# Conditioned block with gated recurrence, token mixers and product-key expert layer

A Trainium2 kernel in Tile, and a series of changes to it. Each change is traced through the code, then its result is given.

Python generators such as `g_even`, `g_routed`, `g_dense` and `g_gather` trace the instructions, and `run` interleaves them by estimated engine time and by keys in `ready`. Tiles 2 to 5 go through a dense pass over the expert tables in split F16, while tiles 0, 1, 6, 7 and `NT` fetch single expert rows by indirect DMA: `u_items` reduces them on VectorE and `v_items` accumulates them on TensorE in `pv`. Every pool tag has a fixed number of slots; a tile takes a slot at its first write and returns it after its last access, and data dependencies are tracked by the framework. PSUM holds the rotating tag "f", one slot for `ptc`, and one each for `acc0` and `acc1`. Layer norms use `bn_stats`, `bn_aggr` and a bit-trick reciprocal square root refined by Newton steps in `rstd_of`.

## The inputs

The reference program's inputs, by name, type and shape:

~~~text
x_prompt: float32 [1, 1024, 1024]
x_sample: float32 [8, 4, 1024]
state_mlstm_C: float32 [1, 8, 4, 128, 128]
state_mlstm_n: float32 [1, 8, 4, 128]
state_mlstm_m: float32 [1, 8, 4]
state_pool: float32 [1, 8, 15, 256]
c_prompt: float32 [1, 1024]
c_sample: float32 [8, 1024]
w_ada: float32 [1, 1024, 6144]
b_ada: float32 [1, 6144]
w_in: float32 [1, 1024, 2824]
b_gate: float32 [1, 8]
mh_g: float32 [1, 512]
sgu_g: float32 [1, 256]
sgu_b: float32 [1, 256]
w_s: float32 [1, 4, 128, 128]
b_s: float32 [1, 4, 128]
w_pool: float32 [1, 4, 64, 64]
pool_scale: float32 [1, 256]
w_o: float32 [1, 1024, 1024]
ln1_g: float32 [1, 1024]
ln1_b: float32 [1, 1024]
w_pq: float32 [1, 1024, 2048]
peer_keys: float32 [1, 8, 2, 128, 128]
peer_u: float32 [1, 16384, 1024]
peer_v: float32 [1, 16384, 1024]
ln2_g: float32 [1, 1024]
ln2_b: float32 [1, 1024]
~~~

## The kernel

This version passes the check below. Parts that the changes do not touch are left out, as marked.

~~~python
from contextlib import ExitStack
import concourse.bass as bass
import concourse.tile as tile
from concourse import mybir
from concourse._compat import with_exitstack
F32 = mybir.dt.float32
F16 = mybir.dt.float16
BF16 = mybir.dt.bfloat16
I32 = mybir.dt.int32
U32 = mybir.dt.uint32
U16 = mybir.dt.uint16
AF = mybir.ActivationFunctionType
ALU = mybir.AluOpType
AX = mybir.AxisListType
P = 128
D = 1024
KD = D // P
NT = 8
NS = 32
NB = 8
H = 4
DH = 128
EPS = 1e-5
ALPHA = 2.0 ** 0.25
FAR = 1.0e4
LOW = -3.0e38
BUFS = {"ws": 3, "x": 2, "s": 6, "h": 8, "w": 3, "t": 4, D: 1, D // 2: 2}
LAG = 4
AHEAD = {}
AHEAD_U, AHEAD_V, AHEAD_F = 0, 0, 4000
PHASES = (
    (None, {"g_main": 1.0, "g_even": 0.7, "g_odd": 0.7, "g_mixed": 0.5, "g_routed": 0.5, "g_gather": 0.7}),
    (("routed", 0), {"g_main": 1.0, "g_even": 0.6, "g_odd": 0.6, "g_mixed": 0.6, "g_routed": 0.6, "g_gather": 0.5}),
    ("build", {"g_gates": 0.7, "g_even": 0.5, "g_odd": 0.5, "g_mixed": 0.5, "g_routed": 0.5, "g_gather": 0.7}),
    ("late", {"g_gather": 0.8}),
)
NROW = 7
MB = 2.78
GATHERED = (0, 1, 6, 7, NT)
DENSE = (2, 3, 4, 5)
PASSES = [0, 1], [2, 3, 4, 5, 6, 7, 8]
FRONT = [0, 1], [2, 3], [4, 5], [6]
BACK = [7, NT],
ND = len(DENSE) * P
TB = 32
BB = 16
NL = 6
GROUP = 4
SW, SU, SV, SG_, SC = 2.0 ** 8, 2.0 ** 8, 2.0 ** 6, 2.0 ** 12, 0.25
CANDS = [(j, 16 // (j + 1)) for j in range(16)]
NCAND = sum(n for _, n in CANDS)
def _cand_blocks():
    blocks, o, j = [], 0, 0
    while j < 16:
        w = 16 // (j + 1)
        n = 1
        while j + n < 16 and 16 // (j + n + 1) == w:
            n += 1
        blocks.append((j, n, w, o))
        o += n * w
        j += n
    return blocks
@with_exitstack
def kernel_body(ctx: ExitStack, tc: tile.TileContext, A, O):
    nc = tc.nc
    mm, tr = nc.tensor.matmul, nc.tensor.transpose
    V, S = nc.vector, nc.scalar
    small = ctx.enter_context(tc.tile_pool(name="small", bufs=1))
    dram = ctx.enter_context(tc.tile_pool(name="dram", bufs=1, space=bass.MemoryType.DRAM))
    psum = ctx.enter_context(tc.tile_pool(name="psum", bufs=1, space=bass.MemoryType.PSUM))
    class Scope:
        def __init__(self, name, side=None):
            self.cm = tc.tile_pool(name=name, bufs=1, side=side)
            self.pool = self.cm.__enter__()
        def close(self):
            self.cm.__exit__(None, None, None)
        def tile(self, name, shape, dtype=F32, bufs=1, tag=None):
            return self.pool.tile(list(shape), dtype, name=name, tag=tag or name, bufs=bufs)
    cur = {"front": Scope("front"), "proj": Scope("proj"), "rows": Scope("rows", "right")}
    def fin(name, n=D):
        if "fin" in cur:
            return cur["fin"].tile(name, (P, n), F32, BUFS[n], f"fin{n}")
        return xslab(name, (P, n)) if n == D else stream(name, (P, n))
    def run(*parts):
        busy = [0.0, 0.0, 0.0]
        parts = [[0.0, i, g, None] for i, g in enumerate(parts)]
        now = 0.0
        late = False
        while parts:
            if "late" in ready and not late:
                late = True
                now = max(busy)
                for x in parts:
                    x[0] = now
            p = min(x for x in parts if x[3] is None or x[3] in ready)
            if p[3] is not None:
                p[0], p[3] = max(p[0], now), None
            now = p[0]
            ahead = AHEAD.get(p[2].__name__, 0)
            tc.cur_priority -= ahead
            c = next(p[2], "end")
            tc.cur_priority += ahead
            if c == "end":
                parts.remove(p)
            elif c[0] == "wait":
                p[3] = c[1]
            else:
                end = now
                for e in range(3):
                    if c[e]:
                        busy[e] = max(busy[e], now) + c[e]
                        end = max(end, busy[e])
                p[0] += (end - now) * next(w for k, w in reversed(PHASES) if k is None or k in ready).get(p[2].__name__, 1.0)
    def xslab(name, shape=(P, D), dtype=F32):
        return cur["front"].tile(name, shape, dtype, BUFS["x"], "x")
    def slab(name, shape=(P, D), dtype=F32):
        return cur["front"].tile(name, shape, dtype, BUFS["s"], "s")
    def stream(name, shape=(P, D)):
        return cur["front"].tile(name, shape, F32, BUFS["ws"], "ws")
    def half(name, shape=(P, 528), dtype=F32):
        return cur["front"].tile(name, shape, dtype, BUFS["h"], "h")
    W = {}
    def bank(name, shape=(P, 512)):
        return psum.tile(list(shape), F32, name=name, tag="f", bufs=5)
    def keep(name, shape, dtype=F32, bufs=1):
        return small.tile(list(shape), dtype, name=name, tag=name, bufs=bufs)
    def work(name, shape, dtype=F32, bufs=1):
        return cur["front"].tile(name, shape, dtype, bufs)
    def load(name, src, dtype=F32, alloc=None):
        t = (alloc or work)(name, src.shape, dtype)
        nc.sync.dma_start(t, src)
        return t
    ada_d = dram.tile([9, 6 * D], F32, name="ada_d")
    ycat_d = dram.tile([NT + 1, P, KD, P], F32, name="ycat_d")
    G_d = dram.tile([ND // TB, P, P, TB], F32, name="G_d")
    qkvo_d = dram.tile([NT + 1, P, 4, 512], F32, name="qkvo_d")
    xd_d = dram.tile([len(DENSE), P, 2, KD, P], F16, name="xd_d")
    x1_d = dram.tile([NT + 1, P, D], F32, name="x1_d")
    x2_d = dram.tile([NT + 1, P, D], F32, name="x2_d")
    SH2, G1, SC2, G2 = 2048, 3072, 4096, 5120
    cT = half("cT", (P, KD, 32))
    nc.sync.dma_start(cT, A["cT"])
    ident = load("ident", A["ident"], alloc=keep)
    ce = half("ce", (P, KD, 32))
    S.activation(ce, cT, AF.Exp, scale=-1.0)
    V.tensor_scalar(ce, ce, 1.0, None, op0=ALU.add)
    V.reciprocal(ce, ce)
    V.tensor_mul(cT, cT, ce)
    adaT = work("adaT", [P, 4, 4, 9])
    GB = keep("GB", [P, 2, KD])
    held = {}
    def g_ada(bi):
        cols = [c0 + e for c0 in ((0, 1024), (3072, 2048), (4096, 5120))[bi] for e in (0, 512)]
        ps = bank("ps_ada")
        ab = held[bi] = stream("adab", (P, 512))
        for q in range(4):
            nc.sync.dma_start(ab[32 * q:32 * q + 32, :], A["b_ada"][0:1, cols[q]:cols[q] + 512].to_broadcast([32, 512]))
        if bi == 2:
            gb = stream("ln1", (P, 2, 512))
            for e, nm in enumerate(("ln1_g", "ln1_b")):
                for q in range(2):
                    nc.sync.dma_start(gb[32 * q:32 * q + 32, e, :], A[nm][0:1, q * 512:q * 512 + 512].to_broadcast([32, 512]))
        for k in range(KD):
            w = []
            for j in range(2):
                s = slab("wada")
                nc.sync.dma_start(s, A["w_ada"][k * P:(k + 1) * P, cols[2 * j]:cols[2 * j] + 1024])
                w.append(s)
            for q in range(4):
                mm(ps[32 * q:32 * q + 32, :], lhsT=cT[:, k, :], rhs=w[q // 2][:, (q % 2) * 512:(q % 2) * 512 + 512],
                   start=(k == 0), stop=(k == KD - 1), skip_group_check=True)
            yield 1.2, 0, 1.05 * MB
        V.tensor_add(ab, ps, ab)
        def by_channel(b):
            pt = bank("ps_adaT", (P, 4, P))
            for j in range(4):
                tr(pt[:, j, :], b[:, j * P:(j + 1) * P], ident)
            return pt
        if bi == 0:
            V.tensor_scalar(ab[64:128, :], ab[64:128, :], 1.0, None, op0=ALU.add)
            S.activation(adaT, by_channel(ab).rearrange("p j (q c) -> p j q c", q=4)[:, :, :, 0:9], AF.Copy)
        elif bi == 2:
            sc, sh = ab[0:64, :], held[1][0:64, :]
            V.tensor_scalar(sc, sc, 1.0, None, op0=ALU.add)
            V.tensor_mul(gb[0:64, 1, :], gb[0:64, 1, :], sc)
            V.tensor_add(sh, sh, gb[0:64, 1, :])
            V.tensor_mul(sc, sc, gb[0:64, 0, :])
            for e, b in enumerate((ab, held[1])):
                pt = by_channel(b)
                for q in range(2):
                    V.tensor_copy(GB[:, e, 4 * q:4 * q + 4], pt[:, :, 32 * q])
                for q in range(4):
                    c0 = (2 - e) * 2048 + q * 512
# ... lines 194 to 197 left out
    def load_block(c0, w=512, split=True):
        kk = 2048 // w
        r = [[], []] if split else [[]]
        for i in range(0, KD, kk):
            if not split:
                u = cur["proj"].tile("w", (P, kk, w), F32, BUFS["w"])
# ... lines 204 to 206 left out
            u = cur["proj"].tile("w", (P, 2, kk, w), F16, BUFS["w"])
# ... lines 208 to 214 left out
            for e in range(2):
                r[e] += [u[:, e, k, :] for k in range(kk)]
        return r
    def product(out, t, w, cs=None):
        n = NS if t == NT else P
        ps = ((0, 0),) if len(w) == 1 else ((0, 0), (0, 1), (1, 0))
        for i, (a, b) in enumerate(ps):
            for k in range(KD):
                x = X_[t][a][:, k, :n]
                y = w[b][k] if cs is None else w[b][k][:, cs]
                mm(out, lhsT=x if cs is None else y, rhs=y if cs is None else x, start=(i + k == 0),
                   stop=(i == len(ps) - 1 and k == KD - 1))
    C = {}
    def load_consts():
        W["g"] = load("w_g", A["w_g"])
        for nm in ("bgT", "cmask", "cmask_s", "id4", "mhgT", "mneg_s", "keep_s", "bmask_s"):
            C[nm] = load(nm, A[nm])
        ones = C["ones"] = work("ones4", [4, P])
        V.memset(ones, 1.0)
        o1 = C["ones1"] = work("ones1", [P, 1])
        V.memset(o1, 1.0)
        V.memset(Cst, 0.0)
    def load_mix_consts():
        mt = cur["proj"].tile
        C["band"] = load("band", A["band0"], alloc=mt)
        for nm in ("bandp", "band_s", "bandb_s", "psT", "wpool", "wsT", "wsT_s"):
            C[nm] = load(nm, A[nm], alloc=mt)
        for nm in ("sgu_g", "sgu_b"):
            C[nm] = mt(nm, [P, 256])
            nc.sync.dma_start(C[nm], A[nm].to_broadcast([P, 256]))
        for nm, n in (("wsT", P), ("wsT_s", NS)):
            nc.gpsimd.affine_select(out=C[nm], in_=C[nm], pattern=[[0, 4], [1, n]], compare_op=ALU.is_ge, fill=0.0,
                                    base=0, channel_multiplier=-1)
        for nm, n in (("bs", P), ("bs_s", NS)):
            b = C[nm] = mt(nm, [P, 2, n])
            for e in range(2):
                for c in range(2):
                    nc.sync.dma_start(b[64 * e:64 * e + 64, c, :], A[nm][2 * c + e:2 * c + e + 1, :].to_broadcast([64, n]))
    Cst = work("Cst", [P, H, 132])
    m_prev = {}
    pin = {}
    Y_ = {}
    top = {}
    ready = set()
    X_ = {}
    def modulated(t):
        n = NS if t == NT else P
        X = xslab("X", (P, KD, n))
        if t < NT:
            nc.sync.dma_start(X, A["xT"][t])
            for k in range(KD):
                S.activation(X[:, k, :], X[:, k, :], AF.Identity, scale=adaT[:, k % 4, 2 + k // 4, 0:1],
                             bias=adaT[:, k % 4, k // 4, 0:1])
        else:
            nc.sync.dma_start(X, A["xT_s"])
            for k in range(KD):
                x3 = X[:, k, :].rearrange("p (b i) -> p b i", b=NB)
                for a, op in ((1, ALU.mult), (0, ALU.add)):
                    V.tensor_tensor(out=x3, in0=x3,
                                    in1=adaT[:, k % 4, 2 * a + k // 4, 1:9].unsqueeze(2).to_broadcast([P, NB, 4]), op=op)
        pg = bank("pg", (P, 8))
        for k in range(KD):
            mm(pg[:n, :], lhsT=X[:, k, :n], rhs=W["g"][:, k, :], start=(k == 0), stop=(k == KD - 1))
        S.activation(gates[:n, t, :], pg[:n, :], AF.Copy)
        X_[t] = [X]
        if t not in PASSES[0]:
            d = cur["proj"].tile(f"X{t}", (P, 2, KD, n), F16)
            X_[t] = [d[:, 0], d[:, 1]]
            S.activation(d[:, 0], X, AF.Copy)
            V.tensor_sub(d[:, 1], X, d[:, 0])
    def rstd_of(mv, n, g, eps=EPS):
        v = mv[:n, :, 1]
        ve = keep("ve", [P, 4], bufs=2)[:n, :g]
        y = keep("vy", [P, 4], bufs=2)[:n, :g]
        y2 = keep("vy2", [P, 4], bufs=2)[:n, :g]
        V.tensor_scalar(ve, v, eps, None, op0=ALU.add)
        V.tensor_scalar(y.bitcast(I32), ve.bitcast(I32), 1, None, op0=ALU.arith_shift_right)
        V.tensor_scalar(y.bitcast(I32), y.bitcast(I32), -1.0, float(0x5F3759DF), op0=ALU.mult, op1=ALU.add)
        for i in range(3):
            V.tensor_mul(y2, y, y)
            V.tensor_mul(y2, y2, ve)
            V.tensor_scalar(y2, y2, -0.5, 1.5, op0=ALU.mult, op1=ALU.add)
            V.tensor_mul(v if i == 2 else y, y, y2)
    def heads(a):
        return a.rearrange("p (h c) -> p h c", h=H)
    def g_proj(t, j, w):
        n = NS if t == NT else P
        f = 1.0 if t in PASSES[0] else 1.0 / SW
        d = half("QKVO"[j]) if t == 0 else cur["proj"].tile("out", (P, 512), F32, 2)
        b = bank("pj")
        dh, bh = heads(d[:, 0:512]), heads(b)
        if j < 2:
            for h in range(H):
                product(bh[:, h, :n], t, w, slice(h * P, h * P + P))
            S.activation(dh[:, :, :n], bh[:, :, :n], AF.Copy, scale=f * DH ** -0.5 if j == 0 else f)
        else:
            product(b[:n], t, w)
            if j == 2 and t == 0:
                d4 = heads(d)
                V.memset(d4[:, :, 128:129], 1.0)
                S.activation(d4[:, :, 0:128], bh, AF.Copy)
            elif j == 2:
                S.activation(d[:n], b[:n], AF.Copy, scale=f)
            else:
                d3 = d[:n, 0:512]
                S.activation(d3, b[:n], AF.Exp, scale=-f)
                S.activation(d3, d3, AF.Ln, bias=1.0)
                S.activation(d3, d3, AF.Exp, scale=-1.0)
        if t == 0:
            held[j, "qkvo"] = d
        elif j < 2:
            nc.sync.dma_start(heads(qkvo_d[t, :, j, :])[:, :, :n], dh[:, :, :n])
        else:
            nc.sync.dma_start(qkvo_d[t, :n, j, :], d[:n])
        if j == 3:
            ready.add(("proj", t))
        yield 6.9 if t in PASSES[0] else 5.2, 0, 0.25 * MB
    gates = work("gates", [P, NT + 1, 8])
    def g_rec(t):
        if t > 0:
            yield from wait(("state", t - 1))
        yield from wait(("proj", t))
        smp = t == NT
        n = NS if smp else P
        nb = NB if smp else 1
        L = n // nb
        if t == 0:
            qT, kT, VT, SG = (held.pop((j, "qkvo")) for j in range(4))
            VT = heads(VT)
        else:
            qT, kT, VT = half("Q"), half("K"), half("VT", (P, H, 132))
            for j, d in enumerate((qT, kT)):
                nc.sync.dma_start(heads(d[:, 0:512])[:, :, :n], heads(qkvo_d[t, :, j, :])[:, :, :n])
            V.memset(VT[:n, :, 128:129], 1.0)
            nc.sync.dma_start(VT[:n, :, 0:128], heads(qkvo_d[t, :n, 2, :]))
        qT, kT = (heads(d[:, 0:512]) for d in (qT, kT))
        yield 0, 0, 0.75 * MB
        gt = gates[:, t, :]
        pgT = bank("pgT", (4, 2, P))
        for e in range(2):
            tr(pgT[:, e, :n], gt[:n, 4 * e:4 * e + 4], ident[:n, :n])
        R = work("rows", [4, 6, P], bufs=1)
        ri, lf, rb, ra, rm, t0 = (R[:, i, :n] for i in range(6))
        RT = work("rowsT", [4, 4, P], bufs=1)
        S.activation(ri, pgT[:, 0, :n], AF.Identity, bias=C["bgT"][:, 0:1])
# ... lines 360 to 409 left out
        TT = work("TT", [P, 4, 4], bufs=2)
# ... lines 411 to 414 left out
        WP = half("WP", (P, H, P))
# ... lines 416 to 429 left out
        KW = half("KW", (P, 512))
# ... lines 431 to 433 left out
        HN = half("HN", (P, H, 132))
# ... lines 435 to 469 left out
        if t > 0:
            SG = half("SG")
            nc.sync.dma_start(SG[:n, 0:512], qkvo_d[t, :n, 3, :])
        SG = SG[:n, 0:512]
# ... lines 474 to 493 left out
        Y = y_tile(t, 0)
# ... lines 495 to 500 left out
    def y_tile(t, h):
        if t == 0:
            if t not in Y_:
                Y_[t] = slab("Y", (P, KD, P))
            return Y_[t][:, 4 * h:4 * h + 4, :]
        return half("YA", (P, 4, P)) if h == 0 else heads(cur["proj"].tile("out", (P, 512), F32, 2))
    def y_done(t, h, Y):
        n = NS if t == NT else P
        if t > 0:
            nc.sync.dma_start(ycat_d[t, :, 4 * h:4 * h + 4, :n], Y[:, :, :n])
        ready.add(("y", t, h))
    def g_mixers(t, wvp, wu):
# ... lines 513 to 521 left out
        VN = mt("VN", [P, 4, 64])
# ... lines 523 to 541 left out
        US = mt("US", [P, 2, P])
# ... lines 543 to 567 left out
        PL = mt("PL", [P, 2, P])
        S.activation(PL[:, :, :n], pp[:, :, :n], AF.Copy)
        yield 1.0, 0, 0
        Y = y_tile(t, 1)
# ... lines 572 to 587 left out
    def g_state_s(qT, KW, VT, TT, HN, dg):
# ... lines 589 to 597 left out
        for h in range(H):
            CT = xslab("CT_s", (P, NB, P))
# ... lines 600 to 638 left out
    def bc_row(name, col, t, alloc=slab, n=D):
        s = alloc(name)
        if t < NT:
            nc.sync.dma_start(s[:, 0:n], ada_d[0:1, col:col + n].to_broadcast([P, n]))
        else:
            for i in range(4):
                nc.sync.dma_start(s[i:NS:4, 0:n], ada_d[1:9, col:col + n])
        return s
    def par_row(name, c):
        s = fin(name, c.stop - c.start)
        nc.sync.dma_start(s, A[name][:, c].to_broadcast([P, c.stop - c.start]))
        return s
    blocks = _cand_blocks()
    rk = half("rank", (P, 2, 256))
# ... lines 653 to 657 left out
    def ln_rows(z, n):
        st = keep("st", [P, 4, 6], bufs=2)
        mv = keep("mv", [P, 4, 2], bufs=2)
        for e in range(2):
            V.bn_stats(st[:n, e, :], z[:n, e * 512:e * 512 + 512])
        V.bn_aggr(mv[:n, 0, :], st[:n, 0:2, :])
        rstd_of(mv[:, 0:1, :], n, 1)
        V.tensor_scalar(z[:n], z[:n], mv[:n, 0, 0:1], mv[:n, 0, 1:2], op0=ALU.subtract, op1=ALU.mult)
    def g_mix(ts):
# ... lines 667 to 690 left out
        for t in ts:
# ... lines 692 to 699 left out
            if t < NT:
                x2T = X2[t] = slab("x2T", (P, KD, P))
                for e in range(2):
                    pt = bank("pt", (P, 4, P))
                    for j in range(4):
                        k = 4 * e + j
                        tr(pt[:, j, :], z[t][:, k * P:(k + 1) * P], ident)
                        S.activation(x2T[:, k, :], pt[:, j, :], AF.Identity, scale=GB[:, 0, k:k + 1], bias=GB[:, 1, k:k + 1])
                yield 1.8, 0, 0
            if t in DENSE:
# ... lines 710 to 716 left out
            if t == NT:
                x2T = X2[t] = slab("x2T", (P, KD, P))
                for e in range(2):
                    pt = bank("pt", (P, 4, P))
                    for j in range(4):
                        k = 4 * e + j
                        tr(pt[:, j, :n], z[t][:n, k * P:(k + 1) * P], ident[:n, :n])
                    S.activation(x2T[:, 4 * e:4 * e + 4, :n], pt[:, :, :n], AF.Copy)
                yield 1.8, 0, 0
    def g_route(ts, early=False):
# ... lines 727 to 770 left out
    def g_choice(ts, early=False):
        for t in ts:
# ... lines 773 to 776 left out
            G = top[t][2][:, 1]
# ... lines 778 to 784 left out
    def g_select(t, n, h0, nh):
        TV, TI, rt = top[t]
        a0, a1 = 2 * h0, 2 * (h0 + nh)
        CA = work("CA", [P, 4, NCAND])[:n]
# ... lines 789 to 798 left out
        TF = work("TF", [P, 8, 16], F16)[:n]
        DI = work("DI", [P, 8, 16], F16)[:n]
# ... lines 801 to 803 left out
        PR = slab("PR", (P, 8, 16, 16), F16)[:n]
        S.activation(PR, DI.unsqueeze(3).to_broadcast([n, 8, 16, 16]), AF.Copy)
        yield 0, 1.7, 0
        PV = work("PV", [P, 4, 16])[:n]
        PI = work("PI", [P, 4, 16], U32)[:n]
# ... lines 809 to 816 left out
        IF, G = rt[:n, 0, h0:h0 + nh], rt[:n, 1, h0:h0 + nh]
        V.tensor_tensor(out=G, in0=PV, in1=PV[:, :, 0:1].to_broadcast([n, nh, 16]), op=ALU.subtract)
        PF = work("PF", [P, 2, 4, 16], F16)[:n]
        WK = slab("WK", (P, 2, 4, 16, 16), F16)[:n]
        GE, OF = WK[:, 0], WK[:, 1]
        steps = lambda e: rank[:n, e].unsqueeze(1).to_broadcast([n, nh, 16, 16])
        over = lambda a: a.unsqueeze(2).to_broadcast([n, nh, 16, 16])
        def total(X):
            for k in (8, 4, 2, 1):
                V.tensor_add(X[:, :, 0:k, :], X[:, :, 0:k, :], X[:, :, k:2 * k, :])
# ... lines 827 to 858 left out
    def g_x_split(i, t):
        x2T = X2[t]
        d = slab("xs", (P, 2, KD, P), F16)
        S.activation(d[:, 0], x2T, AF.Copy, scale=scale[:, 0:1])
        V.scalar_tensor_tensor(out=d[:, 1], in0=x2T, scalar=scale[:, 0:1], in1=d[:, 0], op0=ALU.mult, op1=ALU.subtract)
        nc.sync.dma_start(xd_d[i], d)
        yield 0, 1.2, 0.5 * MB
    def g_weights(i, t):
        sc = cur["build"]
        if "rep" not in C:
            C["rep"] = sc.tile("rep", [P, P, BB], F16)
            V.tensor_copy(C["rep"], iota16.unsqueeze(2).to_broadcast([P, P, BB]))
        IF, G = (top[t][2][:, e].rearrange("p h j -> p (h j)") for e in range(2))
        pt = bank("ptg", (P, 2, P))
        tr(pt[:, 0, :], IF, ident)
        tr(pt[:, 1, :], G, ident)
        ix = sc.tile("ix", [P, 2, P], I32)
        V.tensor_copy(ix[:, 0, :], pt[:, 0, :])
        V.tensor_scalar(ix[:, 1, :], ix[:, 0, :], P - 1, None, op0=ALU.bitwise_and)
        V.tensor_scalar(ix[:, 0, :], ix[:, 0, :], 7, None, op0=ALU.arith_shift_right)
        fx = sc.tile("fx", [P, 4, P], F16, 2)
        fl = sc.tile("fl", [P, P], F32, 2)
        V.tensor_copy(fx[:, 0:2, :], ix)
        V.tensor_scalar(fx[:, 2, :], pt[:, 1, :], SG_, None, op0=ALU.mult)
        V.scalar_tensor_tensor(out=fx[:, 3, :], in0=pt[:, 1, :], scalar=SG_, in1=fx[:, 2, :], op0=ALU.mult,
                               op1=ALU.subtract)
        V.tensor_copy(fl, fx[:, 3, :])
        yield 0.4, 1.0, 0
        for b in range(P // BB):
            ab = sc.tile("ab", [P, 3, P, BB], F16, 2)
            f = [fx[:, j, b * BB:b * BB + BB].unsqueeze(1).to_broadcast([P, P, BB]) for j in range(4)]
            eq = sc.tile("eq", [P, P, BB], F16)
# ... lines 891 to 896 left out
            if b * BB % TB == 0:
                gs = [sc.tile("gs", [P, 64, TB], F32, 3) for _ in range(2)]
# ... lines 899 to 910 left out
    def g_dense(sc):
        nch = P
        npair = GROUP // 2
        U, US, GL, PS, COEF, VR, VS, ACC, PO = ({} for _ in range(9))
        xd = sc.tile("xd", [P, len(DENSE), 2, KD, P], F16)
        nc.sync.dma_start(xd, xd_d.rearrange("i p a k t -> p i a k t"))
        for i in range(len(DENSE)):
            ACC[i] = sc.tile(f"acc{i}", [P, D])
        def ld_g(q):
            if q < nch // 4:
                w = GL[q] = sc.tile("g8", [P, ND // TB, 4, TB], F32, 2)
                nc.sync.dma_start(w, G_d[:, :, 4 * q:4 * q + 4, :].rearrange("b p c t -> p b c t"))
        def ld_u(n):
            if n < nch:
                U[n] = sc.tile("u", [P, KD, P], F32, 2)
                nc.sync.dma_start(U[n], A["peer_uT"][n])
        def sp_u(n):
            if n < nch:
                u = U.pop(n)
                us = US[n] = sc.tile("us", [P, 2, KD, P], F16, 2)
                S.activation(us[:, 0], u, AF.Copy, scale=SU)
                V.scalar_tensor_tensor(out=us[:, 1], in0=u, scalar=SU, in1=us[:, 0], op0=ALU.mult, op1=ALU.subtract)
        pv3 = A["peer_v"].rearrange("(a b) d -> a b d", b=P)
        def ld_v(x):
            if x < 2 * npair * (nch // GROUP):
                g, e, q = x // (2 * npair), x // npair % 2, x % npair
                VR[x] = sc.tile("v", [P, 2, 512], F32, 2)
                c0 = g * GROUP + 2 * q
                nc.sync.dma_start(VR[x], pv3[:, c0:c0 + 2, e * 512:e * 512 + 512])
        def sp_v(x):
            if x in VR:
                v = VR.pop(x)
                vs = VS[x] = sc.tile("vs", [P, 2, 2, 512], F16, 2 * npair)
                S.activation(vs[:, 0], v, AF.Copy, scale=SV)
                V.scalar_tensor_tensor(out=vs[:, 1], in0=v, scalar=SV, in1=vs[:, 0], op0=ALU.mult, op1=ALU.subtract)
        def mm_s(n):
            us = US.pop(n)
            ps = PS[n] = bank("psd", (P, len(DENSE), P))
            m = 0
            for a, b in ((0, 0), (0, 1), (1, 0)):
                for k in range(KD):
                    mm(ps, lhsT=us[:, a, k, :], rhs=xd[:, :, b, k, :], start=(m == 0), stop=(m == 23))
                    m += 1
        def coef(n):
            ps = PS.pop(n).rearrange("p i t -> p (i t)")
            t = sc.tile("act", [P, ND], F32, 2)
            S.activation(t, ps, AF.Gelu, scale=scale[:, 1:2])
            t3 = t.rearrange("p (b t) -> p b t", t=TB)
            V.scalar_tensor_tensor(out=t3, in0=t3, scalar=scale[:, 2:3], in1=GL[n // 4][:, :, n % 4, :], op0=ALU.mult,
                                   op1=ALU.mult)
            if n % 2 == 0:
                COEF[n // 2] = sc.tile("coef", [P, 2, 2, ND], F16, 2 * npair)
            d = COEF[n // 2][:, n % 2]
            S.activation(d[:, 0, :], t, AF.Copy)
            V.tensor_sub(d[:, 1, :], t, d[:, 0, :])
        def out(g, e, i):
            po = PO[g, e, i] = bank("po")
            m = 0
            for c in range(GROUP):
                d = COEF[(g * GROUP + c) // 2][:, c % 2]
                vs = VS[(2 * g + e) * npair + c // 2]
                for a, b in ((0, 0), (0, 1), (1, 0)):
                    mm(po, lhsT=d[:, a, i * P:(i + 1) * P], rhs=vs[:, b, c % 2, :], start=(m == 0), stop=(m == 3 * GROUP - 1))
                    m += 1
        def acc(g, e, i):
            po = PO.pop((g, e, i))
            a = ACC[i][:, e * 512:e * 512 + 512]
            if g == 0:
                V.tensor_scalar(a, po, scale[:, 3:4], None, op0=ALU.mult)
            else:
                V.scalar_tensor_tensor(out=a, in0=po, scalar=scale[:, 3:4], in1=a, op0=ALU.mult, op1=ALU.add)
        def ready_end():
            for i, t in enumerate(DENSE):
                E[i] = cur["fin"].tile(f"e{i}", (P, D))
                nc.sync.dma_start(E[i], x1_d[t])
                yield
            for i in range(len(DENSE)):
                alpha_x1(E[i], P)
                yield
        def end(i):
            z = ACC[i]
            V.tensor_mul(z, z, R["g2"])
            V.tensor_add(z, z, E[i])
            ln_rows(z, P)
            V.tensor_mul(z, z, R["ln2_g"])
            V.tensor_add(z, z, R["ln2_b"])
            nc.sync.dma_start(O["y_p"][DENSE[i] * P:(DENSE[i] + 1) * P, :], z)
        E = {}
# ... lines 999 to 1029 left out
                out(*op[1:])
            if j >= len(ops) - 8 or (op[-1] % 2 and (op[0] == "o" or n < GROUP)):
                sp_v(nv)
                ld_v(nv + 2)
                nv += 1
            if j > len(ops) - 60 and j % 3 == 0:
                next(more, None)
            last = op
            yield (5.15, 1.77 + 2.2, 3.7) if op[0] == "s" else (2.58, 0.66, 0)
        acc(*last[1:])
        end(last[3])
        yield 0, 5, 0
    fold = load("fold", A["fold"], alloc=keep)
    it32 = half("iota128", (P, P))
    nc.sync.dma_start(it32, A["iota128"])
    iota16 = keep("iota16", [P, P], F16)
    V.tensor_copy(iota16, it32)
    delta = keep("delta", [P, 32, 32], BF16)
    nc.gpsimd.memset(delta, 0.0)
    nc.gpsimd.affine_select(out=delta, in_=delta, pattern=[[1, 32], [-1, 32]], compare_op=ALU.not_equal, fill=1.0, base=0,
                            channel_multiplier=0)
    coef = {}
    def gather(table, idx):
        s = cur["rows"].tile("row", (P, D), F32, NROW)
        nc.gpsimd.indirect_dma_start(out=s[:], out_offset=None, in_=A[table],
                                     in_offset=bass.IndirectOffsetOnAxis(ap=idx, axis=0))
        return s
    def u_items(t):
        smp = t == NT
        n = NS if smp else P
        IF, G = (top[t][2][:, e].rearrange("p h j -> p (h j)") for e in range(2))
        x2 = cur["rows"].tile("x2u", [P, D])
        ii = keep("ii", [P, P], I32, bufs=2)
        sv = keep("sv", [P, P], bufs=2)
        if smp:
            fr = keep("fr", [P, NS])
            for q in range(4):
                nc.sync.dma_start(x2[32 * q:32 * q + 32, :], x2_d[t, :NS, :])
                nc.sync.dma_start(fr[32 * q:32 * q + 32, :], IF[:NS, 32 * q:32 * q + 32])
            V.tensor_copy(ii[:, :NS], fr)
        else:
            nc.sync.dma_start(x2, x2_d[t])
        def step(k):
            if not smp and k % 16 == 0:
                V.tensor_copy(ii[:, k:k + 16], IF[:, k:k + 16])
            s = gather("peer_u", ii[:, k:k + 1])
            def use():
                V.tensor_tensor_reduce(out=s, in0=s, in1=x2, scale=1.0, scalar=0.0, op0=ALU.mult, op1=ALU.add,
                                       accum_out=sv[:, k:k + 1])
            return use
        for k in range(NS if smp else P):
            yield lambda k=k: step(k)
        def finish():
            if smp:
                s2 = keep("s2", [NS, P])
                for q in range(4):
                    nc.sync.dma_start(s2[:, 32 * q:32 * q + 32], sv[32 * q:32 * q + 32, :NS])
                a = s2
            else:
                a = sv
            S.activation(a[:n], a[:n], AF.Gelu)
            V.tensor_mul(a[:n], a[:n], G[:n])
            pt = psum.tile([P, 2, P], F32, name="ptc", tag="g", bufs=1)
            tr(pt[:, 0, :n], a[:n], ident[:n, :n])
            tr(pt[:, 1, :n], IF[:n], ident[:n, :n])
            cT_ = keep("cT_", [P, P], bufs=2)
            iT = keep("iT", [P, P], I32, bufs=2)
            V.tensor_copy(cT_[:, :n], pt[:, 0, :n])
            V.tensor_copy(iT[:, :n], pt[:, 1, :n])
            coef[t] = (cT_, iT)
        yield finish
    def v_items(t):
        smp = t == NT
        cT_, iT = coef[t]
        pv = [psum.tile([P, 512], F32, name=f"acc{e}", tag=f"acc{e}", bufs=1) for e in range(2)]
        nj = 8 if smp else 32
        hold = {}
        for j in range(nj):
            for q in range(4):
                def step(j=j, q=q):
                    if j % 2 == 0 and q == 0:
                        ce_ = hold["c"] = cur["rows"].tile("cexp", [P, 2, 4, 32], F32, 2)
                        if smp:
                            cv = cT_[:, 4 * j:4 * j + 8].rearrange("p (j q) -> p j q", q=4)
                            dv = delta[:, 4 * j:4 * j + 8, :].rearrange("p (j q) c -> p j q c", q=4)
                        else:
                            cv = cT_.rearrange("p (q j) -> p j q", q=4)[:, j:j + 2, :]
                            dv = delta[:, j:j + 2, :].unsqueeze(2).to_broadcast([P, 2, 4, 32])
                        V.tensor_tensor(out=ce_, in0=cv.unsqueeze(3).to_broadcast([P, 2, 4, 32]), in1=dv, op=ALU.mult)
                    tok = 4 * j + q if smp else 32 * q + j
                    s = gather("peer_v", iT[:, tok:tok + 1])
                    l = hold["c"][:, j % 2, q, :]
                    def use():
                        for e in range(2):
                            mm(pv[e][32 * q:32 * q + 32, :], lhsT=l, rhs=s[:, e * 512:e * 512 + 512], start=(j == 0),
                               stop=(j == nj - 1), skip_group_check=True)
                    return use
                yield step
        def finish():
            src = pv
            if smp:
                src = []
                if R:
                    f = cur["fin"].tile("zf", (P, D))
                    fs = [f[:, 0:512], f[:, 512:1024]]
                else:
                    fs = [fin("fsum", 512) for _ in range(2)]
                for e in range(2):
                    V.tensor_copy(fs[e], pv[e])
                yield 0, 1.2, 0
                for e in range(2):
                    b = bank("pfold")
                    mm(b[:NS], lhsT=fold, rhs=fs[e], start=True, stop=True)
                    src.append(b)
                yield 1.8, 0, 0
            if R:
                yield from g_finish(t, NS if smp else P, src)
            else:
                finish_tile(t, NS if smp else P, src)
        yield finish
    R = {}
    def load_rows():
        for nm in ("g2", "ln1_g", "ln1_b", "ln2_g", "ln2_b"):
            R[nm] = cur["fin"].tile("r_" + nm, (P, D))
            nc.sync.dma_start(R[nm], (ada_d[0:1, G2:G2 + D] if nm == "g2" else A[nm]).to_broadcast([P, D]))
    def alpha_x1(x, n):
        V.scalar_tensor_tensor(out=x[:n], in0=x[:n], scalar=ALPHA, in1=R["ln1_g"][:n], op0=ALU.mult, op1=ALU.mult)
        V.scalar_tensor_tensor(out=x[:n], in0=R["ln1_b"][:n], scalar=ALPHA, in1=x[:n], op0=ALU.mult, op1=ALU.add)
    ahead = {}
    def g_ahead(t):
        n = NS if t == NT else P
        x = cur["fin"].tile("x1f", (P, D))
        nc.sync.dma_start(x[:n], x1_d[t, :n, :])
        ahead[t] = x, bc_row("g2s", G2, t, lambda nm: cur["fin"].tile(nm, (P, D))) if t == NT else R["g2"]
        yield
        yield
        alpha_x1(x, n)
        yield
    def g_finish(t, n, src):
        x, g2 = ahead.pop(t)
        z = cur["fin"].tile("zf", (P, D))
# ... lines 1171 to 1255 left out
    def g_even():
        for t in range(0, NT + 1, 2):
            yield from g_rec(t)
    def g_odd():
        for t in range(1, NT, 2):
            yield from g_rec(t)
    def g_gates():
        yield from wait("build")
        for i, t in enumerate(DENSE):
            yield from wait(("routed", t))
            yield from g_weights(i, t)
            ready.add(("weights", t))
    def g_cond():
        yield from wait(("ada", 0))
        yield from g_ada(1)
        yield from g_ada(2)
        yield from g_scale()
# ... lines 1273 to 1286 left out
    def g_routed():
        for ts in FRONT + BACK:
            yield from wait(("mixed", ts[0]))
            ready.add(("routing", ts[0]))
            yield from g_route(ts, early=(ts[0] == 0))
    def g_chosen():
        for ts in list(FRONT) + list(BACK):
            yield from wait(("scored", ts[0]))
            yield from g_choice(ts, early=(ts[0] == 0))
            if ts == FRONT[-1]:
                ready.add("chosen")
        ready.add("last")
    pend = []
    def flush(n):
        while len(pend) > n:
            ahead, use = pend.pop(0)
            tc.cur_priority -= ahead
            use()
            tc.cur_priority += ahead
    def g_gather():
        todo = list(GATHERED)
        t = us = vs = None
        nu = nv = iu = iv = 0
        soon = iter(())
        done = []
        while todo or us or vs or done:
            if us is None and todo and (todo[0], 0) in ready and len(done) < 2:
                t = todo.pop(0)
                us, iu = list(u_items(t)), 0
                nu = len(us) - 1
            if vs is None and done:
                vs, iv = list(v_items(done[0])), 0
                nv = len(vs) - 1
            need = None
            if us:
                need = ("routed", t) if iu == nu else (t, 7 if t == NT else iu // 16)
            if us and need in ready and (not vs or iu * nv <= 1.4 * iv * nu):
                if iu == nu:
                    flush(0)
                    tc.cur_priority -= AHEAD_F
                    us[-1]()
                    tc.cur_priority += AHEAD_F
                    us = None
                    done.append(t)
                    continue
                pend.append((AHEAD_U, us[iu]()))
                iu += 1
                c = 0, 1.14, 1.46
            elif vs:
# ... lines 1336 to 1341 left out
                if R and iv >= nv - 24 and iv % 4 == 0:
                    if iv == nv - 24:
                        soon = g_ahead(done[0])
                    next(soon, None)
                pend.append((AHEAD_V, vs[iv]()))
                iv += 1
                c = 0.43, 0, 1.46
# ... lines 1349 to 1356 left out
def wait(key):
    yield "wait", key
_OUTS = {
# ... lines 1360 to 1363 left out
def _arrays(np, i):
# ... lines 1365 to 1393 left out
    a["bs"], a["bs_s"] = f(bs), f(np.tile(bs[:, :4], (1, NB)))
# ... lines 1395 to 1422 left out
    a["mneg_s"] = f(np.tile(np.where(first, LOW, 0.0), (4, 1)))
    a["keep_s"] = f(np.tile(np.where(first, 0.0, 1.0), (4, 1)))
# ... lines 1425 to 1428 left out
    a["delta"] = f(np.broadcast_to(np.eye(32)[None], (P, 32, 32)))
    return a
def kernel(**inputs):
    import numpy as np
# ... lines 1433 to 1436 left out
    A = {k: nc.dram_tensor(f"in_{k}", v.shape, F32, kind="ExternalInput").ap() for k, v in arrays.items()}
    O = {k: nc.dram_tensor(f"out_{k}", s, F32, kind="ExternalOutput").ap() for k, s in _OUTS.items()}
# ... lines 1439 to 1444 left out
    c = np.ascontiguousarray
    return (
        o["y_p"].reshape(1, 1024, D), o["y_s"].reshape(NB, 4, D),
        c(Cp[:, :, :128].transpose(1, 2, 0)).reshape(1, 1, 4, 128, 128), c(Cp[:, :, 128].T).reshape(1, 1, 4, 128),
# ... lines 1449 to 1453 left out
~~~

## The check

Each version is built for the chip and then run in the instruction-level simulator with its race detector on. The run must end, and the outputs must be finite and agree with the reference within bounds. A version can fail by a data race (a PSUM bank conflict among them), a semaphore race, a deadlock, NaN or inf, wrong values, a read of memory that it has not written, or a refusal by the build. The simulator fills memory that was never written with NaN and refuses most reads of bytes that still belong to an earlier tile. Tile gives a tile its slot at its first write; tiles of one tag take their slots in the order in which the code first writes them, while other ready work may be reordered; a deadlock over slots is found when the kernel is built.

## Change 1, to the kernel above

~~~diff
--- before.py
+++ after.py
@@ -27,7 +27,7 @@
 BUFS = {"ws": 3, "x": 2, "s": 6, "h": 8, "w": 3, "t": 4, D: 1, D // 2: 2}
 LAG = 4
 AHEAD = {}
-AHEAD_U, AHEAD_V, AHEAD_F = 0, 0, 4000
+AHEAD_U, AHEAD_V, AHEAD_F = 0, 3000, 4000
 PHASES = (
     (None, {"g_main": 1.0, "g_even": 0.7, "g_odd": 0.7, "g_mixed": 0.5, "g_routed": 0.5, "g_gather": 0.7}),
     (("routed", 0), {"g_main": 1.0, "g_even": 0.6, "g_odd": 0.6, "g_mixed": 0.6, "g_routed": 0.6, "g_gather": 0.5}),
@@ -290,11 +290,11 @@
         V.tensor_scalar(ve, v, eps, None, op0=ALU.add)
         V.tensor_scalar(y.bitcast(I32), ve.bitcast(I32), 1, None, op0=ALU.arith_shift_right)
         V.tensor_scalar(y.bitcast(I32), y.bitcast(I32), -1.0, float(0x5F3759DF), op0=ALU.mult, op1=ALU.add)
-        for i in range(3):
+        for i in range(4):
             V.tensor_mul(y2, y, y)
             V.tensor_mul(y2, y2, ve)
             V.tensor_scalar(y2, y2, -0.5, 1.5, op0=ALU.mult, op1=ALU.add)
-            V.tensor_mul(v if i == 2 else y, y, y2)
+            V.tensor_mul(v if i == 3 else y, y, y2)
     def heads(a):
         return a.rearrange("p (h c) -> p h c", h=H)
     def g_proj(t, j, w):
~~~

The change raises AHEAD_V from 0 to 3000 and gives rstd_of a fourth Newton step, with the write to v moved to that step. Two things are to be checked: whether the matmuls that flush issues for v_items keep their accumulation order in pv and leave the slots of "row" and "cexp" free of a wait cycle, and whether v holds the reciprocal square root when rstd_of ends.

`flush` pops `pend` from the front, and every v item carries the same 3000, so the matmuls stay in order of j and then q, as their shared `pv` tiles also require. At j == 0 each q sets `start` on its own partitions 32q to 32q + 31. The Trainium skill, "PSUM — Partial Sum Buffer", limits the clearing to the bank and the quadrants written, so no q disturbs another's sum.

`step` writes `row` and, every eighth step, `cexp` at unchanged priority, before its `use` is appended. `use` reads both and writes only `pv`. Moving it forward returns the 7 `row` and 2 `cexp` slots sooner, and it waits for nothing traced after it. The next tile's `v_items` is called only once `vs` is None, so no circle forms.

In `rstd_of`, `ve` is a copy of `v` plus eps. Passes 0 to 2 refine `y`, and pass 3, the last of `range(4)`, matches `i == 3` and writes `y * y2` to `v`. The reciprocal square root stands there when `ln_rows` reads it.

Verdict: it passes the check.

Result: the version passed the check.

## Change 2, on top of change 1

~~~diff
--- before.py
+++ after.py
@@ -121,7 +121,7 @@
         return cur["front"].tile(name, shape, dtype, BUFS["h"], "h")
     W = {}
     def bank(name, shape=(P, 512)):
-        return psum.tile(list(shape), F32, name=name, tag="f", bufs=5)
+        return psum.tile(list(shape), F32, name=name, tag="f", bufs=6)
     def keep(name, shape, dtype=F32, bufs=1):
         return small.tile(list(shape), dtype, name=name, tag=name, bufs=bufs)
     def work(name, shape, dtype=F32, bufs=1):
@@ -1089,7 +1089,7 @@
                 a = sv
             S.activation(a[:n], a[:n], AF.Gelu)
             V.tensor_mul(a[:n], a[:n], G[:n])
-            pt = psum.tile([P, 2, P], F32, name="ptc", tag="g", bufs=1)
+            pt = bank("ptc", (P, 2, P))
             tr(pt[:, 0, :n], a[:n], ident[:n, :n])
             tr(pt[:, 1, :n], IF[:n], ident[:n, :n])
             cT_ = keep("cT_", [P, P], bufs=2)
~~~

The change raises the slots of PSUM tag "f" from five to six and takes the ptc tile from bank instead of from its own tag "g". Two things are to be checked: whether tags "f", "acc0" and "acc1" together fit the eight PSUM banks, and whether ptc, written at priority AHEAD_F, takes its place among the tiles of "f" without a cycle of waits.

In the version it starts from, "f" has five slots and "g", "acc0" and "acc1" have one each, eight banks in all. A bank is 2 KiB per partition: (P, 512) and (P, 4, P) in F32 fill one, and the 1 KiB of (P, 2, P) is padded to one. `ptc` was the tile of "g", so the count is now 6 + 1 + 1 = 8, and it fits.

`ptc` enters "f" in code order, whatever `AHEAD_F` is. Its transposes read `a`, `IF` and `ident`, all in SBUF. In the dense pass `mm_s` issues all 24 matmuls of `psd` and `out` all 12 of `po` without a yield; their readers `coef` and `acc` run on ScalarE and VectorE and need nothing from `ptc`. Of the other "f" tiles in the printed lines only `ps_ada` has a yield between its writes, and it is over before routing, because `x2T` needs `GB`.

Two `V.tensor_copy` calls empty `ptc` into `cT_` and `iT`, each with bufs=2. `len(done) < 2` when u items start leaves at most one earlier pair in use, so a slot is there and no circle forms.

Verdict: it passes the check.

Result: the version passed the check.

## Change 3, on top of change 2

~~~diff
--- before.py
+++ after.py
@@ -290,11 +290,11 @@
         V.tensor_scalar(ve, v, eps, None, op0=ALU.add)
         V.tensor_scalar(y.bitcast(I32), ve.bitcast(I32), 1, None, op0=ALU.arith_shift_right)
         V.tensor_scalar(y.bitcast(I32), y.bitcast(I32), -1.0, float(0x5F3759DF), op0=ALU.mult, op1=ALU.add)
-        for i in range(4):
+        for i in range(3):
             V.tensor_mul(y2, y, y)
             V.tensor_mul(y2, y2, ve)
             V.tensor_scalar(y2, y2, -0.5, 1.5, op0=ALU.mult, op1=ALU.add)
-            V.tensor_mul(v if i == 3 else y, y, y2)
+            V.tensor_mul(v if i == 2 else y, y, y2)
     def heads(a):
         return a.rearrange("p (h c) -> p h c", h=H)
     def g_proj(t, j, w):
@@ -1089,7 +1089,7 @@
                 a = sv
             S.activation(a[:n], a[:n], AF.Gelu)
             V.tensor_mul(a[:n], a[:n], G[:n])
-            pt = bank("ptc", (P, 2, P))
+            pt = psum.tile([P, 2, P], F32, name="ptc", tag="acc0", bufs=1)
             tr(pt[:, 0, :n], a[:n], ident[:n, :n])
             tr(pt[:, 1, :n], IF[:n], ident[:n, :n])
             cT_ = keep("cT_", [P, P], bufs=2)
~~~

The change returns rstd_of to three Newton steps, with v written at i == 2, and moves ptc from bank to the single slot of tag "acc0". Two things are to be checked: whether v receives the last Newton result before its callers read it, and whether ptc of one tile and pv[0] of another can each release the "acc0" slot without waiting on the other.

The loop runs i = 0, 1, 2 on `ve`, a copy of `v` plus eps. Passes 0 and 1 write `y`; pass 2 meets `v if i == 2 else y` and writes the third Newton result to `v`, which `ln_rows` reads afterwards. The first place holds.

`v_items` takes the one "acc0" slot with its matmul at j == 0 and returns it only after its `finish` has had `pv` read. `len(done) < 2` admits the next tile's u items beside it, and `iu * nv <= 1.4 * iv * nu` passes iu == nu from iv = 92 of nv = 128. `us[-1]()` then writes `ptc` with up to 36 steps into `pv[0]` still to come.

The transposes come before those matmuls in the code, and inside `tc.manual_schedule()`, which is open around the rest of `g_dense`, TensorE takes its instructions in the order of the code whatever `AHEAD_F` and `AHEAD_V` are, so the transposes stand first on TensorE. The transposes wait for the slot, the slot for those steps, and the steps for the transposes. Seven unread `row` tiles fill `NROW = 7`, the next gather waits too, and the build deadlocks.

Verdict: it deadlocks.

Result: the version deadlocked.

~~~text
DeadlockException: Deadlock detected!
Tile v_19141 (needed by I-19142, InstDMACopy from kernel.py::939) is waiting for a slot of tag 'v' (without tag= or offset=, a tile's tag is its name) of pool 'dense' (bufs=2); all of that tag's slots are held by v_18936, v_19034.
Tile ptc_19091 (needed by I-19092, InstMatmult from kernel.py::1093) is waiting for a slot of tag 'acc0' of pool 'psum' (bufs=1); all of that tag's slots are held by acc0_14516.
Tile row_19221 (needed by I-19224, InstDMACopy from kernel.py::1054) is waiting for a slot of tag 'row' (without tag= or offset=, a tile's tag is its name) of pool 'rows' (bufs=7); all of that tag's slots are held by row_19098, row_19120, row_19143, row_19147, row_19184, row_19190, row_19215.
[cut]
~~~

## Change 4, on top of change 1

~~~diff
--- before.py
+++ after.py
@@ -294,7 +294,7 @@
             V.tensor_mul(y2, y, y)
             V.tensor_mul(y2, y2, ve)
             V.tensor_scalar(y2, y2, -0.5, 1.5, op0=ALU.mult, op1=ALU.add)
-            V.tensor_mul(v if i == 3 else y, y, y2)
+            V.tensor_mul(v if i == 2 else y, y, y2)
     def heads(a):
         return a.rearrange("p (h c) -> p h c", h=H)
     def g_proj(t, j, w):
~~~

The change moves the write to v in rstd_of from the pass i == 3 to the pass i == 2, in a loop of four passes. Two things are to be checked: whether the pass at i == 3 leaves v and its inputs y and ve in a valid state, and whether the value in v is accurate enough for ln_rows and the other callers.

Before the loop `ve` takes `v` plus eps and `y` takes the seed; both lie in tiles of their own. Passes 0 and 1 write `y`, pass 2 writes `y * y2` to `v`, and pass 3 selects `y` again. Pass 3 reads `y`, which pass 2 left at its second-step value, and `ve`, which nothing in the loop writes; `y2` is rebuilt from them first. Its one lasting output is `y`, which no line reads afterwards. `v` is written once, at i == 2, and stays as it is.

The value in `v` has had three Newton steps. From a seed error of about 3.5 percent, each step giving 1.5 e², the errors run below 2e-3, near 5e-6 and near 4e-11. The last is far under the fp32 rounding of about 6e-8, so a fourth step has nothing left to remove. `ln_rows` multiplies by `mv[:n, 0, 1:2]`, and every other caller gets its factor from the same `v` slice, with its own `eps` already inside `ve`. Each reads a reciprocal square root whose error is no more than fp32 rounding.

Verdict: it passes the check.

Result: the version passed the check.

## Change 5, on top of change 1

~~~diff
--- before.py
+++ after.py
@@ -1089,7 +1089,7 @@
                 a = sv
             S.activation(a[:n], a[:n], AF.Gelu)
             V.tensor_mul(a[:n], a[:n], G[:n])
-            pt = psum.tile([P, 2, P], F32, name="ptc", tag="g", bufs=1)
+            pt = psum.tile([P, 2, P], F32, name="ptc", tag="acc0", bufs=1)
             tr(pt[:, 0, :n], a[:n], ident[:n, :n])
             tr(pt[:, 1, :n], IF[:n], ident[:n, :n])
             cT_ = keep("cT_", [P, P], bufs=2)
~~~

The change moves the ptc tile in the finish of u_items from tag "g" to tag "acc0", whose single slot v_items also uses for pv[0]. Two things are to be checked: whether ptc and pv[0] of successive tiles follow each other in that slot without a cycle of waits, and whether the priorities AHEAD_F and AHEAD_V leave every read of one ahead of the other's first write.

`v_items` allocates `pv[0]` under "acc0" with bufs=1; its first matmul, at j == 0, takes the slot, and the reads that its `finish` traces release it. `g_gather` runs the next tile's u items at the same time. At iu == nu the test `iu * nv <= 1.4 * iv * nu` becomes 128 <= 1.4 iv, true from iv = 92. `us[-1]()` then traces the transposes into `ptc` while up to 36 of 128 steps, each with a matmul into `pv[0]`, are still untraced. So `ptc` needs the slot before the earlier tile has finished with it.

The order of the code goes against it: the transposes come first, and inside `tc.manual_schedule()`, which is open around the rest of `g_dense`, TensorE takes its instructions in that order whatever `AHEAD_F` and `AHEAD_V` are. So the remaining steps stand behind `ptc`. `ptc` waits for `pv[0]`, `pv[0]` for those steps, and those steps for `ptc`.

Their gathers fill the 7 `row` slots and stop. The dense matmuls stand behind as well, and on VectorE `acc`, which reads their results, comes before `sp_v`, so the two `v` slots are never freed. The build finds a deadlock.

Verdict: it deadlocks.

Result: the version deadlocked.

~~~text
DeadlockException: Deadlock detected!
Tile v_19253 (needed by I-19254, InstDMACopy from kernel.py::939) is waiting for a slot of tag 'v' (without tag= or offset=, a tile's tag is its name) of pool 'dense' (bufs=2); all of that tag's slots are held by v_19048, v_19146.
Tile ptc_19203 (needed by I-19204, InstMatmult from kernel.py::1093) is waiting for a slot of tag 'acc0' of pool 'psum' (bufs=1); all of that tag's slots are held by acc0_14628.
Tile row_19333 (needed by I-19336, InstDMACopy from kernel.py::1054) is waiting for a slot of tag 'row' (without tag= or offset=, a tile's tag is its name) of pool 'rows' (bufs=7); all of that tag's slots are held by row_19210, row_19232, row_19255, row_19259, row_19296, row_19302, row_19327.
[cut]
~~~
